# A change to a kernel

A Trainium2 kernel in Tile. Each change is traced through the code before it is run; then its result is given, and at the end why.

## The inputs

From the reference program:

~~~python
D_MODEL = 2048
BATCH = 1
SEQ = 256
DEPTH = 2
C_A = 512
H_B = 16
HEAD_DIM = 64
C_B = H_B * HEAD_DIM
C_C = 512
POOL_WINDOWS = (2, 4, 8, 16)
N_POOL_GROUPS = len(POOL_WINDOWS)
C_G = C_C // N_POOL_GROUPS
MIX_WIDTH = C_A + C_B + C_C
IN_WIDTH = 2 * C_A + 3 * C_B + C_C
CONV_WIDTH = 31
CONV_HALF = CONV_WIDTH // 2
DILATED_PATTERNS = ((128, 1), (512, 4), (2048, 16))
ATTN_BLOCK = 64
ROT_DIM = HEAD_DIM // 4
ROPE_THETA = 500000.0
FFN_HIDDEN = int(math.ceil((8 * D_MODEL / 3) / 256) * 256)
EPS = 1e-6
NEG = -1e30
kernel_name = "hybrid_conv_dilatedattn_pool_encoder"
_drawn_inputs = setup_inputs
def setup_inputs(seed: int = 0) -> dict:
    key = jax.random.key(seed)
    ks = jax.random.split(key, 20)
    f32 = jnp.float32
    def nrm(k, shape, scale):
        return jax.random.normal(k, shape, f32) * scale
    def gain(k, shape):
        return 1.0 + 0.05 * jax.random.normal(k, shape, f32)
    return {
        "x": jax.random.normal(ks[0], (BATCH, SEQ, D_MODEL), f32),
        "w_in": nrm(ks[1], (DEPTH, D_MODEL, IN_WIDTH), D_MODEL ** -0.5),
        "conv_w": nrm(ks[2], (DEPTH, CONV_WIDTH, C_A), CONV_WIDTH ** -0.5),
        "conv_b": nrm(ks[3], (DEPTH, C_A), 0.02),
        "conv_ln_g": gain(ks[4], (DEPTH, C_A)),
        "conv_ln_b": nrm(ks[5], (DEPTH, C_A), 0.02),
        "pool_w": nrm(ks[6], (DEPTH, N_POOL_GROUPS, C_G, C_G), C_G ** -0.5),
        "pool_scale": gain(ks[7], (DEPTH, C_C)),
        "g_mix": gain(ks[8], (DEPTH, MIX_WIDTH)),
        "w_out": nrm(ks[9], (DEPTH, MIX_WIDTH, D_MODEL), MIX_WIDTH ** -0.5),
        "g_pre_mix": gain(ks[10], (DEPTH, D_MODEL)),
        "g_post_mix": gain(ks[11], (DEPTH, D_MODEL)),
        "g_pre_ffn": gain(ks[12], (DEPTH, D_MODEL)),
        "g_post_ffn": gain(ks[13], (DEPTH, D_MODEL)),
        "w_gate": nrm(ks[14], (DEPTH, D_MODEL, FFN_HIDDEN), D_MODEL ** -0.5),
        "w_up": nrm(ks[15], (DEPTH, D_MODEL, FFN_HIDDEN), D_MODEL ** -0.5),
        "w_down": nrm(ks[16], (DEPTH, FFN_HIDDEN, D_MODEL), FFN_HIDDEN ** -0.5),
    }
def setup_inputs(seed=0):
    import zlib
    import numpy as np
    out = dict(_drawn_inputs(seed))
    spreads = {}
    factors = {'conv_ln_b': 4.083}
    for name, (base, spread) in spreads.items():
        noise = np.random.default_rng([zlib.crc32(name.encode()), seed]).standard_normal(out[name].shape)
        drawn = base * np.exp(spread * noise) if base else spread * noise
        out[name] = __import__('jax').numpy.asarray(drawn.astype(out[name].dtype))
    for name, factor in factors.items():
        out[name] = (out[name] * factor).astype(out[name].dtype)
    return out
~~~

## The kernel

This version passes the check below.

~~~python
from contextlib import ExitStack
import concourse.bass as bass
import concourse.tile as tile
from concourse import mybir
from concourse._compat import with_exitstack
F32 = mybir.dt.float32
F32R = mybir.dt.float32r
AF = mybir.ActivationFunctionType
ALU = mybir.AluOpType
AX = mybir.AxisListType
P = 128
S = 256
NT = S // P
D = 2048
KD = D // P
DEPTH = 2
C_A = 512
C_B = 1024
HALF_B = C_B // 2
HD = 64
ROT = 16
NHH = HALF_B // HD
FFN = 5632
CW = 31
CPAD = CW // 2
EPS = 1e-6
NB = 512
WIN_POOL = (2, 4, 8, 16)
LAG = 4
LEAD = 2
AHEAD = 3
RING = 8
RAW = 4
WARM = 2
@with_exitstack
def hybrid_encoder_kernel(
    ctx: ExitStack,
    tc: tile.TileContext,
    x, w_in, conv_w, conv_b, conv_ln_g, conv_ln_b, pool_w, pool_scale, g_mix,
    w_out, g_pre_mix, g_post_mix, g_pre_ffn, g_post_ffn, w_gate, w_up, w_down,
    c_ident, c_mask, c_rope, c_pool, out,
):
    nc = tc.nc
    ctx.enter_context(tc.manual_schedule())
    cst = ctx.enter_context(tc.tile_pool(name="cst", bufs=1))
    xp = ctx.enter_context(tc.tile_pool(name="xp", bufs=1))
    s4 = ctx.enter_context(tc.tile_pool(name="s4", bufs=23))
    s2 = ctx.enter_context(tc.tile_pool(name="s2", bufs=6))
    sm = ctx.enter_context(tc.tile_pool(name="sm", bufs=3))
    rawp = ctx.enter_context(tc.tile_pool(name="rawp", bufs=RAW))
    hlp = ctx.enter_context(tc.tile_pool(name="hlp", bufs=RING))
    acc0 = ctx.enter_context(tc.tile_pool(name="acc0", bufs=2, space=bass.MemoryType.PSUM))
    acc1 = ctx.enter_context(tc.tile_pool(name="acc1", bufs=2, space=bass.MemoryType.PSUM))
    trp = ctx.enter_context(tc.tile_pool(name="trp", bufs=2, space=bass.MemoryType.PSUM))
    scp = ctx.enter_context(tc.tile_pool(name="scp", bufs=1, space=bass.MemoryType.PSUM))
    pop = ctx.enter_context(tc.tile_pool(name="pop", bufs=1, space=bass.MemoryType.PSUM))
    accp = (acc0, acc1)
    class Job:
        def __init__(self, w, c0, kts, stat, done):
            self.w, self.c0, self.kts, self.stat, self.done = w, c0, kts, stat, done
            self.ps = [None, None]
    groups = []
    segments = []
    def add_jobs(jobs):
        for job in jobs:
            n = len(job.kts)
            for i in range(0, n, 2):
                groups.append((job, i))
    raw_t = {}
    hl_t = {}
    ptr = {"dma": 0, "prep": 0}
    def emit_dma(g):
        job, i = groups[g]
        k0 = job.kts[i][0]
        assert job.kts[i + 1][0] == k0 + 1
        t = rawp.tile([P, 2, NB], F32, tag="raw", name="raw")
        nc.sync.dma_start(
            t,
            job.w[k0 * P : (k0 + 2) * P, job.c0 : job.c0 + NB].rearrange(
                "(k p) n -> p k n", p=P
            ),
        )
        raw_t[g] = t
    def emit_prep(g):
        raw = raw_t.pop(g)
        hl = hlp.tile([P, 2, 2, NB], F32R, tag="hl", name="hl")
        if g == 0:
            nc.vector.tensor_copy(hl[:, 0], raw)
        else:
            nc.scalar.activation(hl[:, 0], raw, AF.Copy)
        hl_t[g] = hl
        lows.append((raw, hl))
    lows = []
    def flush_low():
        while lows:
            raw, hl = lows.pop(0)
            nc.vector.tensor_tensor(hl[:, 1], raw, hl[:, 0].bitcast(F32), ALU.subtract)
    def pump(limit, tail, low=True):
        pump_high(limit, tail)
        if low:
            flush_low()
    def pump_high(limit, tail):
        while ptr["prep"] < min(limit, len(groups)) and ptr["prep"] < tail + RING:
            while ptr["dma"] < min(ptr["prep"] + RAW, len(groups)):
                emit_dma(ptr["dma"])
                ptr["dma"] += 1
            emit_prep(ptr["prep"])
            ptr["prep"] += 1
    def emit_mm(g, t):
        job, i = groups[g]
        n = len(job.kts)
        if i == 0:
            job.ps[t] = accp[t].tile([P, NB], F32, tag=f"acc{t}", name=f"acc{t}")
        ps = job.ps[t]
        hl = hl_t[g]
        for j in range(2):
            xh, xl = job.stat(t, job.kts[i + j][1])
            first = i + j == 0
            last = i + j == n - 1
            nc.tensor.matmul(ps, xh, hl[:, 0, j], start=first, stop=False)
            nc.tensor.matmul(ps, xh, hl[:, 1, j], start=False, stop=False)
            nc.tensor.matmul(ps, xl, hl[:, 0, j], start=False, stop=last)
        if t == 1:
            hl_t.pop(g)
        if i + 2 >= n:
            job.ps[t] = None
            job.done(t, ps)
    tasks = []
    clock = {"step": 0}
    def spawn(gen, delay=0):
        tasks.append([clock["step"] + delay, gen])
    def run_tasks():
        i = 0
        while i < len(tasks):
            due, gen = tasks[i]
            if due <= clock["step"]:
                try:
                    w = next(gen)
                    tasks[i][0] = clock["step"] + (w or 1)
                except StopIteration:
                    tasks.pop(i)
                    continue
            i += 1
        clock["step"] += 1
    used = {}
    def tr_free():
        k = clock["step"]
        if used.get(k):
            return False
        used[k] = True
        return True
    def rsqrt_sum(ss, cols, name):
        part = None
        for c in range(cols - 1):
            new = sm.tile([P, 1], F32, tag="part", name="part")
            if part is None:
                nc.gpsimd.tensor_scalar(new, ss[:, c : c + 1], EPS, None, ALU.add)
            else:
                nc.gpsimd.tensor_scalar(new, ss[:, c : c + 1], part, None, ALU.add)
            part = new
        ms = sm.tile([P, 1], F32, tag="ms", name="ms")
        nc.gpsimd.tensor_scalar(
            ms, ss[:, cols - 1 : cols], EPS if part is None else part, None, ALU.add
        )
        rs = sm.tile([P, 1], F32, tag=name, name=name)
        nc.gpsimd.tensor_tensor(rs, ms, half_neg, ALU.pow)
        return rs
    def sumsq(dst, src, n):
        junk = sm.tile([P, NB], mybir.dt.bfloat16, tag="scratch", name="junk", bufs=1)
        nc.scalar.activation(junk, src, AF.Square, scale=n ** -0.5, accum_out=dst)
    def transpose4(srcs, dst, gcol):
        pst = trp.tile([P, 4, P], F32, tag="tr", name="tr")
        for j in range(4):
            nc.tensor.transpose(pst[:, j], srcs[j], ident)
        if gcol is None:
            nc.scalar.activation(dst[:, 0], pst, AF.Copy)
            nc.vector.tensor_tensor(dst[:, 1], pst, dst[:, 0].bitcast(F32), ALU.subtract)
        else:
            for j in range(4):
                g = gT[:, gcol + j : gcol + j + 1]
                nc.scalar.activation(dst[:, 0, j], pst[:, j], AF.Copy, scale=g)
            for j in range(4):
                g = gT[:, gcol + j : gcol + j + 1]
                nc.vector.scalar_tensor_tensor(
                    dst[:, 1, j], pst[:, j], g, dst[:, 0, j].bitcast(F32),
                    ALU.mult, ALU.subtract,
                )
    def blocks4(ap):
        return [ap[:, j * P : (j + 1) * P] for j in range(4)]
    def hl_tile(name):
        return s4.tile([P, 2, 4, P], F32R, tag="s4", name=name)
    def buf4(name, shape=(P, NT, NB)):
        return s4.tile(list(shape), F32, tag="s4", name=name)
    xT = {}
    yT = {}
    yB = {}
    fT = {}
    rs_in = {}
    def stat_of(store):
        def stat(t, k):
            tl = store[t, k // 4]
            return tl[:, 0, k % 4], tl[:, 1, k % 4]
        return stat
    def xT_first(t, b):
        d = hl_tile("xT")
        transpose4(blocks4(xt[t, b]), d, 4 * b)
        xT[t, b] = d
    outs = {}
    oss = {}
    gpost = {}
    def load_gain(src, l, dst):
        for h in range(2):
            g = s4.tile([P, 2, NB], F32, tag="s4", name="gain")
            nc.sync.dma_start(
                g, src[l, h * 1024 : (h + 1) * 1024].rearrange("(a n) -> a n", a=2)
                .partition_broadcast(P)
            )
            dst[h] = g
    def out_chunk_final(t, n):
        o = outs[n][:, t]
        if n == 0:
            oss[t] = sm.tile([P, 4], F32, tag=f"oss{t}", name="oss")
        sumsq(oss[t][:, n : n + 1], o, D)
        gain = gpost[n // 2][:, n % 2]
        if n < 2 + (t == 0):
            nc.gpsimd.tensor_tensor(o, o, gain, ALU.mult)
            scaled[t, n] = o
        elif n == 2:
            scaled[t, n] = o
        else:
            og = s2.tile([P, NB], F32, tag="s2", name="og")
            nc.vector.tensor_tensor(og, o, gain, ALU.mult)
            scaled[t, n] = og
    scaled = {}
    rs_post = {}
    def residual_scale(t):
        rs_post[t] = rsqrt_sum(oss[t], 4, f"rsp{t}")
    def late_gain():
        o = scaled[1, 2]
        nc.vector.tensor_tensor(o, o, gpost[1][:, 0], ALU.mult)
    def x_update(t, n):
        nc.vector.scalar_tensor_tensor(
            xt[t, n], scaled[t, n], rs_post[t], xt[t, n], ALU.mult, ALU.add
        )
    def x_store(t, n):
        nc.sync.dma_start(
            out[0, t * P : (t + 1) * P, n * NB : (n + 1) * NB], xt[t, n]
        )
    def xT_next(t, n, gcol):
        d = hl_tile("xT")
        transpose4(blocks4(xt[t, n]), d, gcol + 4 * n)
        xT[t, n] = d
    ssx = {}
    def pre_sumsq(t, ns):
        if 0 in ns:
            ssx[t] = sm.tile([P, 4], F32, tag="ssx", name="ssx")
        for n in ns:
            sumsq(ssx[t][:, n : n + 1], xt[t, n], D)
    def pre_scale(t):
        ss = ssx[t]
        rs_in[t] = rsqrt_sum(ss, 4, f"rsin{t}")
    def mixer_jobs(l):
        st = {}
        bc = {}
        def load_layer():
            st["base"] = clock["step"] - 8
            pq = s4.tile([P, 2, NB], F32, tag="s4", name="pq")
            psc = pq[:, 0]
            nc.sync.dma_start(psc, pool_scale[l].partition_broadcast(P))
            pw = pq[:, 1].rearrange("p (g d) -> p g d", g=4)
            nc.sync.dma_start(pw, pool_w[l].rearrange("g c d -> c g d"))
            bc.update(psc=psc, pw=pw, pm=[])
            yield 3
            for t in range(NT):
                m = s4.tile([P, 4, S], F32, tag="s4", name="pm")
                nc.sync.dma_start(m, c_pool[:, t * P : (t + 1) * P].rearrange("g p s -> p g s"))
                bc["pm"].append(m)
                yield 4
            yield 8
            lnp = s4.tile([P, 2, NB], F32, tag="s4", name="lnp")
            nc.sync.dma_start(lnp[:, 0], conv_ln_g[l].partition_broadcast(P))
            nc.sync.dma_start(lnp[:, 1], conv_ln_b[l].partition_broadcast(P))
            bc["lnp"] = lnp
        def gate_done(t, ps):
            if t == 0:
                st["sig"] = buf4("sig")
            nc.scalar.activation(st["sig"][:, t], ps, AF.Sigmoid, scale=rs_in[t])
        def a_done(t, ps):
            if t == 0:
                st["h"] = buf4("h")
                st["hT"] = buf4("hT", (P, 4, S))
            nc.vector.scalar_tensor_tensor(
                st["h"][:, t], ps, rs_in[t], st["sig"][:, t], ALU.mult, ALU.mult
            )
            spawn(a_transpose(t), 2)
        def a_transpose(t):
            pst = trp.tile([P, 4, P], F32, tag="tr", name="tr")
            for j in range(4):
                nc.tensor.transpose(pst[:, j], st["h"][:, t, j * P : (j + 1) * P], ident)
            nc.scalar.activation(
                st["hT"][:, :, t * P : (t + 1) * P], pst, AF.Copy
            )
            if t == NT - 1:
                spawn(conv_task(), 1)
            return
            yield
        def conv_task():
            acc = buf4("cacc", (P, 4, S))
            n = 0
            for k in [CPAD] + [k for k in range(CW) if k != CPAD]:
                lo, hi = max(0, CPAD - k), min(S, S + CPAD - k)
                for c in range(4):
                    w = cwT[:, c, l * CW + k : l * CW + k + 1]
                    src = st["hT"][:, c, lo + k - CPAD : hi + k - CPAD]
                    if k == CPAD:
                        b = gT[:, G_CB + l * 4 + c : G_CB + l * 4 + c + 1]
                        nc.vector.tensor_scalar(acc[:, c], src, w, b, ALU.mult, ALU.add)
                    else:
                        nc.vector.scalar_tensor_tensor(
                            acc[:, c, lo:hi], src, w, acc[:, c, lo:hi], ALU.mult, ALU.add
                        )
                    n += 1
                    if n % 7 in (0, 3):
                        yield
            yA = buf4("yA")
            st["yA"] = yA
            for t in range(NT):
                yield 2
                pst = trp.tile([P, 4, P], F32, tag="tr", name="tr")
                for c in range(4):
                    nc.tensor.transpose(pst[:, c], acc[:, c, t * P : (t + 1) * P], ident)
                yield
                bs = sm.tile([P, 6], F32, tag="bs", name="bs")
                nc.vector.bn_stats(bs, pst.rearrange("p a b -> p (a b)"))
                mv = sm.tile([P, 2], F32, tag="mv", name="mv")
                nc.vector.bn_aggr(mv, bs)
                ve = sm.tile([P, 1], F32, tag="ve", name="ve")
                nc.gpsimd.tensor_scalar(ve, mv[:, 1:2], EPS, None, ALU.add)
                rstd = sm.tile([P, 1], F32, tag="rstd", name="rstd")
                nc.gpsimd.tensor_tensor(rstd, ve, half_neg, ALU.pow)
                yield
                y = yA[:, t]
                nc.vector.tensor_scalar(
                    y, pst.rearrange("p a b -> p (a b)"), mv[:, 0:1], rstd,
                    ALU.subtract, ALU.mult,
                )
                nc.vector.tensor_tensor(y, y, bc["lnp"][:, 0], ALU.mult)
                nc.vector.tensor_tensor(y, y, bc["lnp"][:, 1], ALU.add)
            yield 1
            for t in range(NT):
                nc.scalar.activation(yA[:, t], yA[:, t], AF.Silu)
            for t in range(NT):
                y = yA[:, t]
                ss = sm.tile([P, 1], F32, tag="ssA", name="ssA")
                sumsq(ss, y, C_A)
                rs = rsqrt_sum(ss, 1, "rsA")
                yield
                nc.scalar.activation(y, y, AF.Copy, scale=rs)
                yield
                while not tr_free():
                    yield
                d = hl_tile("yTA")
                transpose4(blocks4(y), d, G_MX + l * KD)
                yT[t, 0] = d
        def pool_done(t, ps):
            if t == 0:
                st["u"] = buf4("u")
            nc.scalar.activation(st["u"][:, t], ps, AF.Copy, scale=rs_in[t])
            if t == NT - 1:
                spawn(pool_task(), 2)
        def pool_task():
            pT = buf4("pT", (P, 4, S))
            for hf in range(2):
                pst = trp.tile([P, 2, S], F32, tag="tr", name="tr")
                for gi in range(2):
                    g = 2 * hf + gi
                    for t in range(NT):
                        nc.tensor.matmul(
                            pst[:, gi], st["u"][:, t, g * P : (g + 1) * P],
                            bc["pm"][t][:, g], start=t == 0, stop=t == NT - 1,
                        )
                nc.scalar.activation(pT[:, 2 * hf : 2 * hf + 2], pst, AF.Copy)
                yield
            yC = buf4("yC")
            yield
            for t in range(NT):
                pst = trp.tile([P, 4, P], F32, tag="tr", name="tr")
                for g in range(4):
                    nc.tensor.matmul(
                        pst[:, g], pT[:, g, t * P : (t + 1) * P], bc["pw"][:, g],
                        start=True, stop=True,
                    )
                y = yC[:, t]
                nc.vector.tensor_tensor(
                    y, pst.rearrange("p a b -> p (a b)"), bc["psc"], ALU.mult
                )
                ss = sm.tile([P, 1], F32, tag="ssC", name="ssC")
                sumsq(ss, y, C_A)
                rs = rsqrt_sum(ss, 1, "rsC")
                yield 2
                nc.scalar.activation(y, y, AF.Copy, scale=rs)
                yield
            while clock["step"] < st["base"] + 62:
                yield
            for t in range(NT):
                while not tr_free():
                    yield
                d = hl_tile("yTC")
                transpose4(blocks4(yC[:, t]), d, G_MX + l * KD + 12)
                yT[t, 3] = d
                yield
        def qk_done(which, hf):
            def done(t, ps):
                if t == 0:
                    st[which, hf] = buf4(which)
                    st[which + "T", hf] = [
                        s4.tile([P, 4, S], F32R, tag="s4", name=which + "T") for _ in range(2)
                    ]
                z = st[which, hf][:, t]
                nc.scalar.activation(z, ps, AF.Copy, scale=rs_in[t])
                zr = z.rearrange("p (h e) -> p h e", e=HD)[:, :, :ROT]
                pr = ps.rearrange("p (h e) -> p h e", e=HD)[:, :, :ROT]
                tab = sm.tile([P, 2, NHH, ROT], F32, tag="scratch", name="rtmp", bufs=1)
                for c in range(2):
                    cb = rope[:, t, c].unsqueeze(1).to_broadcast([P, NHH, ROT])
                    nc.vector.scalar_tensor_tensor(
                        tab[:, c], pr, rs_in[t], cb, ALU.mult, ALU.mult
                    )
                hr = ROT // 2
                nc.vector.tensor_tensor(
                    zr[:, :, :hr], tab[:, 0, :, :hr], tab[:, 1, :, hr:], ALU.subtract
                )
                nc.vector.tensor_tensor(
                    zr[:, :, hr:], tab[:, 0, :, hr:], tab[:, 1, :, :hr], ALU.add
                )
                used[clock["step"] + 3] = True
                spawn(qk_transpose(which, hf, t), 3)
            return done
        def qk_transpose(which, hf, t):
            pst = trp.tile([P, 4, P], F32, tag="tr", name="tr")
            for j in range(4):
                nc.tensor.transpose(
                    pst[:, j], st[which, hf][:, t, j * P : (j + 1) * P], ident
                )
            hi, lo = (a[:, :, t * P : (t + 1) * P] for a in st[which + "T", hf])
            nc.scalar.activation(hi, pst, AF.Copy)
            nc.vector.tensor_tensor(lo, pst, hi.bitcast(F32), ALU.subtract)
            return
            yield
        def v_done(hf):
            def done(t, ps):
                if t == 0:
                    st["v", hf] = [
                        s4.tile([P, NHH, 2, HD], F32R, tag="s4", name="v") for _ in range(NT)
                    ]
                v = st["v", hf][t].rearrange("p (g e) c d -> p g e c d", e=2)
                pv = ps.rearrange("p (g e d) -> p g e d", e=2, d=HD)
                for e in range(2):
                    hi, lo = v[:, :, e, e], v[:, :, e, 1 - e]
                    nc.scalar.activation(hi, pv[:, :, e], AF.Copy, scale=rs_in[t])
                    nc.vector.scalar_tensor_tensor(
                        lo, pv[:, :, e], rs_in[t], hi.bitcast(F32), ALU.mult, ALU.subtract
                    )
            return done
        def head_task(hf, h):
            qT, kT, v = st["qT", hf], st["kT", hf], st["v", hf]
            pr, r0 = h // 2, (h % 2) * HD
            sc = scp.tile([P, NT, S], F32, tag="sc", name="sc")
            pt = s2.tile([P, NT, S], F32, tag="s2", name="pt")
            mx = sm.tile([P, NT], F32, tag="mx", name="mx")
            den = sm.tile([P, NT], F32, tag="den", name="den")
            for t in range(NT):
                for i, (a, b) in enumerate(((0, 0), (0, 1), (1, 0))):
                    nc.tensor.matmul(
                        sc[:, t], qT[a][r0 : r0 + HD, pr, t * P : (t + 1) * P],
                        kT[b][r0 : r0 + HD, pr], start=i == 0, stop=i == 2,
                    )
            for t in range(NT):
                nc.vector.tensor_tensor_reduce(
                    pt[:, t], sc[:, t], mask[:, (1 - t) * P : (1 - t) * P + S], 1.0, -3.0e38, ALU.add, ALU.max,
                    accum_out=mx[:, t : t + 1],
                )
            nmx = sm.tile([P, NT], F32, tag="nmx", name="nmx")
            nc.gpsimd.tensor_scalar(nmx, mx, -(HD ** -0.5), None, ALU.mult)
            yield
            for t in range(NT):
                nc.scalar.activation(
                    pt[:, t], pt[:, t], AF.Exp, bias=nmx[:, t : t + 1], scale=HD ** -0.5,
                    accum_out=den[:, t : t + 1],
                )
            yield
            rden = sm.tile([P, NT], F32, tag="rden", name="rden")
            nc.vector.reciprocal(rden, den)
            for t in range(NT):
                nc.vector.tensor_scalar(pt[:, t], pt[:, t], rden[:, t : t + 1], None, ALU.mult)
            yield 2
            while not tr_free():
                yield
            pst = trp.tile([P, NT, S], F32, tag="tr", name="tr")
            for kt in range(NT):
                for t in range(NT):
                    nc.tensor.transpose(
                        pst[:, kt, t * P : (t + 1) * P], pt[:, t, kt * P : (kt + 1) * P], ident
                    )
            pT = [s2.tile([P, NT, S], F32R, tag="s2", name="pT") for _ in range(2)]
            nc.scalar.activation(pT[0], pst, AF.Copy)
            nc.vector.tensor_tensor(pT[1], pst, pT[0].bitcast(F32), ALU.subtract)
            yield 2
            if h % 2 == 0:
                st["po", hf] = pop.tile([P, 2, S], F32, tag="po", name="po")
            po = st["po", hf]
            n = 0
            for kt in range(NT):
                vv = v[kt][:, h].rearrange("p c d -> p (c d)")
                for b in range(2):
                    nc.tensor.matmul(
                        po[:, h % 2], vv, pT[b][:, kt], start=n == 0, stop=n == 3,
                    )
                    n += 1
            e = h % 2
            r, r2 = slice(e * HD, (e + 1) * HD), slice((1 - e) * HD, (2 - e) * HD)
            if e == 0:
                st["yv", hf] = s2.tile([P, 2, S], F32, tag="s2", name="yv")
            yv = st["yv", hf]
            nc.scalar.activation(yv[r, 1], po[r2, e], AF.Copy)
            nc.vector.tensor_tensor(yv[r, 0], po[r, e], yv[r, 1], ALU.add)
            if h % 2 == 0:
                return
            if pr == 0:
                yB[hf] = [s4.tile([P, 4, S], F32R, tag="s4", name="yB") for _ in range(2)]
            hi, lo = yB[hf]
            col = G_MX + l * KD + 4 + 4 * hf + pr
            sq = sq_acc
            if (hf, pr) != (0, 0):
                sq = s2.tile([P, S], F32, tag="s2", name="sq")
            y, g = yv[:, 0], gT[:, col : col + 1]
            nc.scalar.activation(hi[:, pr], y, AF.Copy, scale=g)
            nc.scalar.activation(sq, y, AF.Square)
            nc.vector.scalar_tensor_tensor(
                lo[:, pr], y, g, hi[:, pr].bitcast(F32), ALU.mult, ALU.subtract
            )
            if sq is not sq_acc:
                nc.gpsimd.tensor_tensor(sq_acc, sq_acc, sq, ALU.add)
            if hf == 1 and pr == 3:
                yield 2
                ssb = scp.tile([P, NT], F32, tag="sc", name="ssb")
                for t in range(NT):
                    nc.tensor.matmul(
                        ssb[:, t : t + 1], sq_acc[:, t * P : (t + 1) * P], ones,
                        start=True, stop=True,
                    )
                ms = sm.tile([P, NT], F32, tag="msb", name="msb")
                nc.vector.tensor_scalar(ms, ssb, 1.0 / C_B, EPS, ALU.mult, ALU.add)
                rs = sm.tile([P, NT], F32, tag="rsb", name="rsb")
                nc.gpsimd.tensor_tensor(
                    rs, ms, half_neg.to_broadcast([P, NT]), ALU.pow
                )
                for t in range(NT):
                    rs_b[t] = rs[:, t : t + 1]
        rs_b = {}
        def attn_task(hf, pace):
            for h in range(NHH):
                spawn(head_task(hf, h))
                yield pace[h % len(pace)]
        def v_last(hf, pace):
            base = v_done(hf)
            def done(t, ps):
                base(t, ps)
                if t == NT - 1:
                    spawn(attn_task(hf, pace), 1)
            return done
        def k_last(hf, pace):
            base = qk_done("k", hf)
            def done(t, ps):
                base(t, ps)
                if t == NT - 1:
                    spawn(attn_task(hf, pace), 5)
            return done
        kin = [(k, k) for k in range(KD)]
        sx = stat_of(xT)
        q0, k0, v0, p0 = 1024, 2048, 3072, 4096
        wl = w_in[l]
        jobs = [
            Job(wl, C_A, kin, sx, gate_done),
            Job(wl, 0, kin, sx, a_done),
            Job(wl, p0, kin, sx, pool_done),
            Job(wl, q0, kin, sx, qk_done("q", 0)),
            Job(wl, k0, kin, sx, qk_done("k", 0)),
            Job(wl, v0, kin, sx, v_last(0, (2,))),
            Job(wl, q0 + HALF_B, kin, sx, qk_done("q", 1)),
            Job(wl, k0 + HALF_B, kin, sx, k_last(1, (1, 2))),
            Job(wl, v0 + HALF_B, kin, sx, v_done(1)),
        ]
        def sy(t, k):
            if 4 <= k < 12:
                hi, lo = (a[:, k % 4, t * P : (t + 1) * P] for a in yB[k // 4 - 1])
                return hi, lo
            tl = yT[t, k // 4]
            return tl[:, 0, k % 4], tl[:, 1, k % 4]
        def ac_done(n):
            def done(t, ps):
                if t == 0:
                    outs[n] = buf4("out")
                nc.scalar.activation(outs[n][:, t], ps, AF.Copy)
            return done
        def b_done(n):
            def done(t, ps):
                o = outs[n][:, t]
                nc.vector.scalar_tensor_tensor(o, ps, rs_b[t], o, ALU.mult, ALU.add)
                out_chunk_final(t, n)
            return done
        ac = [(k, k) for k in (12, 13, 14, 15, 0, 1, 2, 3)]
        bb = [(k, k) for k in range(4, 12)]
        for n in range(4):
            jobs.append(Job(w_out[l], n * NB, ac, sy, ac_done(n)))
        for n in range(4):
            jobs.append(Job(w_out[l], n * NB, bb, sy, b_done(n)))
        return jobs, load_layer
    def ffn_jobs(l):
        sx = stat_of(xT)
        kin = [(k, k) for k in range(KD)]
        sg = {}
        jobs = []
        parts = ((0, 1, 2, 3), (4, 5, 6, 7), (8, 9, 10))
        def gate_done(t, ps):
            sg[t] = s2.tile([P, NB], F32, tag="s2", name="sg")
            nc.scalar.activation(sg[t], ps, AF.Silu, scale=rs_in[t])
        def up_done(c):
            def done(t, ps):
                f = sg.pop(t)
                nc.vector.scalar_tensor_tensor(f, ps, rs_in[t], f, ALU.mult, ALU.mult)
                def tr():
                    d = hl_tile("fT")
                    transpose4(blocks4(f), d, None)
                    fT[t, c] = d
                    return
                    yield
                spawn(tr(), 1)
            return done
        def stat_f(c0):
            def stat(t, k):
                tl = fT[t, c0 + k // 4]
                return tl[:, 0, k % 4], tl[:, 1, k % 4]
            return stat
        def down_done(pi, n):
            def done(t, ps):
                if pi == 0 and t == 0:
                    outs[n] = buf4("out")
                o = outs[n][:, t]
                if pi == 0:
                    nc.scalar.activation(o, ps, AF.Copy)
                else:
                    nc.vector.tensor_tensor(o, ps, o, ALU.add)
                if pi == len(parts) - 1:
                    out_chunk_final(t, n)
            return done
        for pi, cs in enumerate(parts):
            for c in cs:
                jobs.append(Job(w_gate[l], c * NB, kin, sx, gate_done))
                jobs.append(Job(w_up[l], c * NB, kin, sx, up_done(c)))
            kts = [(cs[0] * 4 + k, k) for k in range(4 * len(cs))]
            for n in range(4):
                jobs.append(Job(w_down[l], n * NB, kts, stat_f(cs[0]), down_done(pi, n)))
        return jobs
    G_MX, G_CB = KD, KD + DEPTH * KD
    G_FF = G_CB + DEPTH * 4
    G_PM = G_FF + DEPTH * KD
    NG = G_PM + (DEPTH - 1) * KD
    seg_info = []
    for l in range(DEPTH):
        jobs, load_layer = mixer_jobs(l)
        a = len(groups)
        add_jobs(jobs)
        seg_info.append((a, len(groups), load_layer, (g_post_mix, l), G_FF + l * KD))
        a = len(groups)
        add_jobs(ffn_jobs(l))
        nxt = G_PM + l * KD if l + 1 < DEPTH else None
        seg_info.append((a, len(groups), None, (g_post_ffn, l), nxt))
    warm = s2.tile([P, NB], F32, tag="s2", name="warm")
    nc.vector.memset(warm, 0.0)
    one3 = cst.tile([P, 3], F32, name="one3")
    tbl, half_neg, ones = (one3[:, i : i + 1] for i in range(3))
    nc.gpsimd.memset(tbl, 0.0)
    nc.scalar.activation(tbl, tbl, AF.Sigmoid)
    wps = scp.tile([P, NB], F32, tag="sc", name="wps")
    for i in range(WARM):
        nc.tensor.matmul(wps, warm[:, :P], warm, start=True, stop=True)
    nc.gpsimd.memset(half_neg, -0.5)
    nc.gpsimd.memset(ones, 1.0)
    sq_acc = cst.tile([P, S], F32, name="sq_acc")
    xt = {}
    for t in range(NT):
        for n in range(4):
            xt[t, n] = xp.tile([P, NB], F32, tag=f"x{t}{n}", name=f"x{t}{n}")
    def load_x(t, n):
        nc.sync.dma_start(
            xt[t, n], x[0, t * P : (t + 1) * P, n * NB : (n + 1) * NB]
        )
    ident = cst.tile([P, P], F32, name="ident")
    g0row = s2.tile([P, P], F32, tag="s2", name="g0row")
    nc.sync.dma_start(ident, c_ident)
    nc.scalar.dma_start(g0row[:KD], g_pre_mix[0].rearrange("(k p) -> k p", p=P))
    for n in range(4):
        for t in range(NT):
            load_x(t, n)
            g = 2 * n + t
            if g < RAW:
                emit_dma(g)
    ptr["dma"] = RAW
    gT = cst.tile([P, NG], F32, name="gT")
    cwT = cst.tile([P, 4, DEPTH * CW], F32, name="cwT")
    mask = cst.tile([P, 3 * P], F32, name="mask")
    rope = cst.tile([P, NT, 2, ROT], F32, name="rope")
    def setup_gains():
        pst = trp.tile([P, 4, P], F32, tag="tr", name="tr")
        nc.tensor.transpose(pst[:, 0, :KD], g0row[:KD], ident[:KD, :KD])
        nc.vector.tensor_copy(gT[:, :KD], pst[:, 0, :KD])
    rows = {}
    def load_setup():
        grow = s2.tile([P, P], F32, tag="s2", name="grow")
        cwrow = s2.tile([P, C_A], F32, tag="s2", name="cwrow")
        nc.sync.dma_start(grow[: DEPTH * KD], g_mix.rearrange("l (k p) -> (l k) p", p=P))
        nc.sync.dma_start(
            grow[DEPTH * KD : DEPTH * (KD + 4)], conv_b.rearrange("l (k p) -> (l k) p", p=P)
        )
        r = DEPTH * (KD + 4)
        nc.sync.dma_start(
            grow[r : r + DEPTH * KD], g_pre_ffn.rearrange("l (k p) -> (l k) p", p=P)
        )
        r += DEPTH * KD
        nc.sync.dma_start(
            grow[r : NG - KD], g_pre_mix[1:].rearrange("l (k p) -> (l k) p", p=P)
        )
        nc.sync.dma_start(cwrow[: DEPTH * CW], conv_w.rearrange("l k c -> (l k) c"))
        nc.sync.dma_start(rope, c_rope.rearrange("(t p) c r -> p t c r", p=P))
        nc.sync.dma_start(mask, c_mask)
        rows.update(grow=grow, cwrow=cwrow)
    def setup_rest():
        grow = rows["grow"]
        m = NG - KD
        pst = trp.tile([P, 4, P], F32, tag="tr", name="tr")
        nc.tensor.transpose(pst[:, 0, :m], grow[:m], ident[:m, :m])
        nc.vector.tensor_copy(gT[:, KD:NG], pst[:, 0, :m])
    def setup_conv():
        cwrow = rows["cwrow"]
        pst = trp.tile([P, 4, P], F32, tag="tr", name="tr")
        n = DEPTH * CW
        for c in range(4):
            nc.tensor.transpose(pst[:, c, :n], cwrow[:n, c * P : (c + 1) * P], ident[:n, :n])
        nc.vector.tensor_copy(cwT, pst[:, :, :n])
    setup_gains()
    def trailing(s, n, first_seg):
        if s >= n:
            return s - LEAD - LAG
        if s >= n - LEAD:
            return n - LEAD - LAG - 1
        if first_seg:
            return s - (1 if s < 12 else LAG)
        return s - LAG
    col = None
    for si, (g0, g1, load_layer, post, pre) in enumerate(seg_info):
        n = g1 - g0
        first_seg = si == 0
        last_seg = si == len(seg_info) - 1
        p1 = g0
        end = n + LEAD + LAG
        if first_seg:
            pump(g0 + 1, g0)
            xT_first(0, 0)
            xT_first(1, 0)
            pump(g0 + 2, g0)
        for s in range(end):
            t0 = g0 + s
            t1 = g0 + trailing(s, n, first_seg)
            if 7 <= s < n - 1:
                pump(t0 + 1 + AHEAD, p1)
            if s == n - 22:
                load_gain(*post, gpost)
            if not last_seg:
                if s == end - 1:
                    pump(g1 + 5, p1, low=False)
            if not first_seg and s in (3, 5, 7, 9):
                xT_next(1, (s - 3) // 2, col)
            if s < n:
                emit_mm(t0, 0)
            if s == n - 1:
                residual_scale(0)
            while p1 < g1 and p1 <= t1:
                emit_mm(p1, 1)
                p1 += 1
            if not last_seg and s == n + 2:
                xT_next(0, 0, pre)
                xT_next(0, 1, pre)
            if last_seg:
                if s == n - 1:
                    for c in range(4):
                        x_update(0, c)
                        x_store(0, c)
                if s == end - 1:
                    late_gain()
                    residual_scale(1)
                    for c in range(4):
                        x_update(1, c)
                        x_store(1, c)
            else:
                if s == n - 1:
                    pump(g1 + 2, p1)
                    x_update(0, 0)
                    x_update(0, 1)
                if s == n:
                    x_update(0, 2)
                    nc.scalar.activation(tbl, tbl, AF.Sigmoid if si % 2 else AF.Silu)
                    pump(g1 + 3, p1)
                if s == n + 1:
                    x_update(0, 3)
                if s == n + 2:
                    pump(g1 + 4, p1)
                if s == end - 1:
                    residual_scale(1)
            if first_seg:
                if s < 6:
                    xT_first(s % 2, s // 2 + 1)
                    pump(t0 + 3, p1)
                if s == 6:
                    pump(t0 + 4, p1)
                if s == 1:
                    load_setup()
                if s == 8:
                    setup_rest()
                if s == 10:
                    setup_conv()
                if s == 6:
                    pre_sumsq(0, range(4))
                    pre_scale(0)
                if s == 7:
                    pre_sumsq(1, range(4))
                    pre_scale(1)
            else:
                if s == 0:
                    flush_low()
                    x_update(1, 0)
                if s in (0, 2):
                    xT_next(0, 2 + s // 2, col)
                if s == 5:
                    late_gain()
                if s in (4, 6, 8):
                    x_update(1, s // 2 - 1)
                if s < 7:
                    pump(t0 + 1 + AHEAD, p1)
                if s < 4:
                    pre_sumsq(0, (s,))
                if s == 3:
                    pre_scale(0)
                if s in (5, 6, 8, 9):
                    pre_sumsq(1, (s - 5 - s // 8,))
                if s == 9:
                    pre_scale(1)
            if load_layer is not None and s == 8:
                spawn(load_layer())
            run_tasks()
        col = pre
    assert not tasks
_INS = ["x", "w_in", "conv_w", "conv_b", "conv_ln_g", "conv_ln_b", "pool_w", "pool_scale",
        "g_mix", "w_out", "g_pre_mix", "g_post_mix", "g_pre_ffn", "g_post_ffn", "w_gate",
        "w_up", "w_down"]
_OUTS = [((1, 256, 2048), "float32")]
def _constants():
    import numpy as np
    ident = np.eye(P, dtype=np.float32)
    pos = np.arange(S)
    d = np.arange(-P, S)[None, :] - np.arange(P)[:, None]
    cnt = (np.abs(d) <= 64).astype(np.int64) + (d % 4 == 0) + (d % 16 == 0)
    mask = np.where(cnt > 0, 8.0 * np.log(np.maximum(cnt, 1)), -1e30).astype(np.float32)
    half = ROT // 2
    inv = np.float32(500000.0) ** (-np.arange(0, ROT, 2, dtype=np.float32) / np.float32(ROT))
    ang = (pos.astype(np.float32)[:, None] * inv.astype(np.float32)[None, :]).astype(np.float32)
    rope = np.zeros((S, 2, ROT), np.float32)
    for i, f in enumerate((np.cos, np.sin)):
        rope[:, i, :half] = f(ang)
        rope[:, i, half:] = f(ang)
    pool = np.zeros((4, S, S), np.float32)
    for g, win in enumerate(WIN_POOL):
        for q in range(S):
            lo, hi = max(q - win // 2, 0), min(q + win - win // 2, S)
            pool[g, lo:hi, q] = 1.0 / (hi - lo)
            pool[g, q, q] -= 1.0
    return {"c_ident": ident, "c_mask": mask, "c_rope": rope, "c_pool": pool}
def kernel(**inputs):
    import numpy as _np
    import concourse.bacc as _bacc
    import concourse.tile as _tile
    from concourse import mybir as _mybir
    from concourse.bass_utils import run_bass_kernel_spmd as _run
    nc = _bacc.Bacc("TRN2", target_bir_lowering=False, num_devices=1)
    arrays, args = {}, []
    feeds = [(name, inputs[name]) for name in _INS] + list(_constants().items())
    for name, value in feeds:
        a = _np.ascontiguousarray(value)
        arrays[f"in_{name}_dram"] = a
        args.append(nc.dram_tensor(f"in_{name}_dram", a.shape, _mybir.dt.from_np(a.dtype), kind="ExternalInput").ap())
    for i, (shape, dtype) in enumerate(_OUTS):
        dt = _mybir.dt.from_np(_np.dtype(dtype))
        args.append(nc.dram_tensor(f"out_{i}_dram", shape, dt, kind="ExternalOutput").ap())
    with _tile.TileContext(nc) as tc:
        hybrid_encoder_kernel(tc, *args)
    r = _run(nc, [arrays], core_ids=[0])
    return r.results[0]["out_0_dram"]
~~~

## The check

Each version is built for the chip and then run in the instruction-level simulator with its race detector on. The run must end, and the outputs must be finite and agree with the reference within bounds. A version can fail by a data race, a semaphore race, a deadlock, NaN or inf, wrong values, a read of memory that it has not written, or a refusal by the build. The simulator fills memory that was never written with NaN and refuses most reads of bytes that still belong to an earlier tile. Tile gives a tile its slot at its first write; tiles of one tag take their slots in the order in which the code first writes them, while other ready work may be reordered; a deadlock over slots is found when the kernel is built.

## Change 1, to the kernel above

~~~diff
--- before.py
+++ after.py
@@ -31,7 +31,7 @@
 AHEAD = 3
 RING = 8
 RAW = 4
-WARM = 2
+WARM = 3
 @with_exitstack
 def hybrid_encoder_kernel(
     ctx: ExitStack,
@@ -159,17 +159,19 @@
                 nc.gpsimd.tensor_scalar(new, ss[:, c : c + 1], part, None, ALU.add)
             part = new
         ms = sm.tile([P, 1], F32, tag="ms", name="ms")
-        nc.gpsimd.tensor_scalar(
-            ms, ss[:, cols - 1 : cols], EPS if part is None else part, None, ALU.add
-        )
+        last = ss[:, cols - 1 : cols]
+        if part is None:
+            nc.gpsimd.tensor_scalar(ms, last, EPS, None, ALU.add)
+        else:
+            nc.scalar.activation(ms, last, AF.Identity, bias=part)
         rs = sm.tile([P, 1], F32, tag=name, name=name)
         nc.gpsimd.tensor_tensor(rs, ms, half_neg, ALU.pow)
         return rs
     def sumsq(dst, src, n):
         junk = sm.tile([P, NB], mybir.dt.bfloat16, tag="scratch", name="junk", bufs=1)
         nc.scalar.activation(junk, src, AF.Square, scale=n ** -0.5, accum_out=dst)
-    def transpose4(srcs, dst, gcol):
-        pst = trp.tile([P, 4, P], F32, tag="tr", name="tr")
+    def transpose4(srcs, dst, gcol, pool=trp, tag="tr"):
+        pst = pool.tile([P, 4, P], F32, tag=tag, name="tr")
         for j in range(4):
             nc.tensor.transpose(pst[:, j], srcs[j], ident)
         if gcol is None:
@@ -248,7 +250,8 @@
         )
     def xT_next(t, n, gcol):
         d = hl_tile("xT")
-        transpose4(blocks4(xt[t, n]), d, gcol + 4 * n)
+        where = {(1, 0): (scp, "sc"), (1, 1): (pop, "po")}.get((t, n), (trp, "tr"))
+        transpose4(blocks4(xt[t, n]), d, gcol + 4 * n, *where)
         xT[t, n] = d
     ssx = {}
     def pre_sumsq(t, ns):
@@ -463,6 +466,7 @@
                     )
             return done
         def head_task(hf, h):
+            gap = 1
             qT, kT, v = st["qT", hf], st["kT", hf], st["v", hf]
             pr, r0 = h // 2, (h % 2) * HD
             sc = scp.tile([P, NT, S], F32, tag="sc", name="sc")
@@ -493,7 +497,7 @@
             nc.vector.reciprocal(rden, den)
             for t in range(NT):
                 nc.vector.tensor_scalar(pt[:, t], pt[:, t], rden[:, t : t + 1], None, ALU.mult)
-            yield 2
+            yield gap
             while not tr_free():
                 yield
             pst = trp.tile([P, NT, S], F32, tag="tr", name="tr")
@@ -505,34 +509,36 @@
             pT = [s2.tile([P, NT, S], F32R, tag="s2", name="pT") for _ in range(2)]
             nc.scalar.activation(pT[0], pst, AF.Copy)
             nc.vector.tensor_tensor(pT[1], pst, pT[0].bitcast(F32), ALU.subtract)
-            yield 2
+            yield gap
             if h % 2 == 0:
                 st["po", hf] = pop.tile([P, 2, S], F32, tag="po", name="po")
-            po = st["po", hf]
+            po = st["po", hf][:, h % 2]
             n = 0
             for kt in range(NT):
                 vv = v[kt][:, h].rearrange("p c d -> p (c d)")
                 for b in range(2):
                     nc.tensor.matmul(
-                        po[:, h % 2], vv, pT[b][:, kt], start=n == 0, stop=n == 3,
+                        po, vv, pT[b][:, kt], start=n == 0, stop=n == 3,
                     )
                     n += 1
+            yield
             e = h % 2
             r, r2 = slice(e * HD, (e + 1) * HD), slice((1 - e) * HD, (2 - e) * HD)
             if e == 0:
-                st["yv", hf] = s2.tile([P, 2, S], F32, tag="s2", name="yv")
+                st["yv", hf] = pt
             yv = st["yv", hf]
-            nc.scalar.activation(yv[r, 1], po[r2, e], AF.Copy)
-            nc.vector.tensor_tensor(yv[r, 0], po[r, e], yv[r, 1], ALU.add)
+            nc.scalar.activation(yv[r, 1], po[r2], AF.Copy)
+            nc.vector.tensor_tensor(yv[r, 0], po[r], yv[r, 1], ALU.add)
             if h % 2 == 0:
                 return
+            yield
             if pr == 0:
                 yB[hf] = [s4.tile([P, 4, S], F32R, tag="s4", name="yB") for _ in range(2)]
             hi, lo = yB[hf]
             col = G_MX + l * KD + 4 + 4 * hf + pr
             sq = sq_acc
             if (hf, pr) != (0, 0):
-                sq = s2.tile([P, S], F32, tag="s2", name="sq")
+                sq = yv[:, 1]
             y, g = yv[:, 0], gT[:, col : col + 1]
             nc.scalar.activation(hi[:, pr], y, AF.Copy, scale=g)
             nc.scalar.activation(sq, y, AF.Square)
@@ -542,7 +548,7 @@
             if sq is not sq_acc:
                 nc.gpsimd.tensor_tensor(sq_acc, sq_acc, sq, ALU.add)
             if hf == 1 and pr == 3:
-                yield 2
+                yield
                 ssb = scp.tile([P, NT], F32, tag="sc", name="ssb")
                 for t in range(NT):
                     nc.tensor.matmul(
@@ -574,7 +580,7 @@
             def done(t, ps):
                 base(t, ps)
                 if t == NT - 1:
-                    spawn(attn_task(hf, pace), 5)
+                    spawn(attn_task(hf, pace), 4)
             return done
         kin = [(k, k) for k in range(KD)]
         sx = stat_of(xT)
@@ -767,7 +773,6 @@
         if first_seg:
             pump(g0 + 1, g0)
             xT_first(0, 0)
-            xT_first(1, 0)
             pump(g0 + 2, g0)
         for s in range(end):
             t0 = g0 + s
@@ -818,6 +823,8 @@
                 if s == end - 1:
                     residual_scale(1)
             if first_seg:
+                if s == 0:
+                    xT_first(1, 0)
                 if s < 6:
                     xT_first(s % 2, s // 2 + 1)
                     pump(t0 + 3, p1)
@@ -841,10 +848,10 @@
                     x_update(1, 0)
                 if s in (0, 2):
                     xT_next(0, 2 + s // 2, col)
-                if s == 5:
+                if s == 4:
                     late_gain()
-                if s in (4, 6, 8):
-                    x_update(1, s // 2 - 1)
+                if s in (3, 5, 7):
+                    x_update(1, s // 2)
                 if s < 7:
                     pump(t0 + 1 + AHEAD, p1)
                 if s < 4:
~~~

### Trace

1. The hunks in diff order:
   - `WARM` goes from 2 to 3: one more matmul into `wps` (tag "sc").
   - `rsqrt_sum` makes its last add a ScalarE Identity with `bias=part` when `cols` > 1.
   - `transpose4` takes a pool and tag. `xT_next` sends (1,0) to "sc" and (1,1) to "po".
   - `head_task`: two waits of 2 become `gap` = 1, and a yield separates the `po` matmuls from their reads. `yv` becomes the even head's `pt`, `sq` becomes `yv[:, 1]`, a yield precedes the finish, and the wait before `ssb` drops to 1.
   - `k_last` delay goes from 5 to 4.
   - `xT_first(1, 0)` moves into step 0.
   - `late_gain` moves to s=4, `x_update(1, 1..3)` to s=3, 5, 7.

2. `WARM`: each `wps` matmul has `start=True, stop=True` and reads `warm`, which the memset filled. Nothing reads the result, so this closes.

3. `rsqrt_sum`: with `cols`=4, three `part` tiles fill three slots. `ms = Identity(last + part)` is the same sum. The Trainium skill gives ACTIVATE as func(scale*in+bias) with [128,1] pointer operands, so `part` [P,1] F32 in SBUF is legal. Could GpSimd and ScalarE wait on each other? GpSimd waits for the earlier `sumsq`, ScalarE for the earlier `part`, then GpSimd's pow for `ms`. Every wait points backward in the code, so there is no cycle. `cols`=1 keeps the old form.

4. `xT_next` into "sc" and "po": [P,4,P] F32 is 2048 B per partition, one bank, the size those tags already hold. Calls fall at s=3 and s=5 of segments 1 to 3. Could an attention tile still be live? The last is `ssb`, whose step is worked out below.

5. Head timing, in mixer steps. A mixer has 9·8+8·4 = 104 groups, and t=1 trails by 4. `v0` (groups 40..47) finishes t=1 at s=51, so `attn_task(0)` starts at 52 and heads begin at T=52,54,...,66. Each tries its transpose at T+3. `qk_done` reserves 58, 62, 66, 70. `pool_task`, earlier in `tasks`, finds 62 taken and uses 63 and 64. `conv_task` starts at 22 and has 35 yields, reaching 57. Its norm steps end at 65, Silu is at 66, and its transposes are at 68 and, 70 being taken, 71. So the head transposes are 55, 57, 59, 61, 65, 67, 69, 72.

6. `po` has one slot. Can a new even head's `po` be written while an older one still has reads to come in code order? Matmuls come one step after the transpose, and reads one step after that. hf=0: `po` is first written at 56, 60, 66, 70. The odd heads' reads are at 59, 63, 69, 74. Each read precedes the next first write; the write after 74 is hf=1's.

7. hf=1: `k1` (groups 56..63) finishes t=1 at s=67, so attention starts at 71. T=71,72,74,75,77,78,80,81, transposes 74,75,77,78,80,81,83,84, `po` first writes 75,78,81,84. Odd reads fall at 77,80,83,86. Hf=0's last read at 74 precedes 75. The slot order holds.

8. Does head 0's `po` matmul at 75 find `v[1]`? `v1` covers groups 64..71, and t=1 finishes at s=75. `emit_mm(p1, 1)` calls `v_done` before `run_tasks()` in the same step. There is no step to spare, but the write comes first. `qT` and `kT` are complete at 70 from `qk_transpose`, one step before the first score matmul at 71.

9. At 76, head 0 reads `po[:, 0]` and head 1 issues `start=True` on `po[:, 1]`. Head 0 stands earlier in `tasks`, so its reads are traced first. The skill says `first_mm` clears bits and not data, and half 0's group is finished. Both halves are one tile, so the tracked bank dependency orders the read against the matmul.

10. `yv = pt`: `pt[:, :]` is last read as scores by the transposes, at least two steps before `yv[r, 1]` is written. Even heads write rows 0..63 of both halves and odd heads rows 64..127, so `y = yv[:, 0]` is complete at the finish. `st["yv", hf]` is replaced only when the next even head reaches its read step: hf=0 sets at 57, 61, 67, 71 against odd fetches at 59, 63, 69, 74; hf=1 sets at 76, 79, 82, 85 against 77, 80, 83, 86. No odd head fetches the wrong one.

11. `sq = yv[:, 1]`: the add into `yv[r, 0]` consumed that half earlier. Square then overwrites all 128 rows and GpSimd adds them to `sq_acc`. For (0,0), `sq_acc` is written directly.

12. Does holding the even `pt` overrun six "s2" slots? Step 66: `pt` of heads 4, 5, 6, 7 is 4; head 4's `pT` pair ends before head 7 begins. Step 67: head 5's `pt` ends with its transposes before its `pT` pair is written, giving 3+2. Step 74: hf=0 head 6, hf=1 heads 0, 1, 2, plus head 0's pair is 6. Step 77: heads 0, 2, 3, 4 plus a pair is 6. Step 80: heads 2, 4, 5, 6 and a pair is again 6. The removed `yv` and `sq` tiles pay for it, and every release precedes the seventh first write.

13. "s4": `yB[0]` is now first written at 60 instead of 61. Live at 60: 8 `xT`, `qT`/`kT`/`v` of hf=0 (6), `q` and its `qT` pair (3), `cacc`, `yC`, `lnp` (3), then `yB` (2): 22. `yA` arrives at 61 and makes 23, the limit. At 66 the `kT` pair may wait for hf=0 head 7's score matmuls, later in code. Those run on TensorE and need `sc`, freed by head 6's reduce at 64, not the waiting ScalarE or VectorE writes. No cycle forms.

14. Consumers: head 7 finishes at 87, `ssb` at 88. hf=1's `yB` is first read by group 90, and `rs_b` by `b_done` at 91. The mixer runs to step 109, so step 4's question closes: no head is live at the next segment's s=3.

15. `xT_first(1, 0)` at s=0: t=1 trails by 1, so group 0 for t=1 comes at s=1, after the write. `xT_first(1, 1)` at s=1 precedes group 2's t=1 use at s=3.

16. `x_update(1, 1)` at 3 precedes `xT_next(1, 1)` at 5. `late_gain` at 4 precedes `x_update(1, 2)` at 5, before its transpose at 7, and `x_update(1, 3)` at 7 precedes 9. `pre_sumsq(1, ...)` at 5, 6, 8, 9 reads updated chunks.

17. Nothing found leads to a failure. The riskiest new access is the `po` matmul reading `v[1]` at step 75, closed by `emit_mm(p1, 1)` standing before `run_tasks()`. Next is "s2" reaching exactly six. The forecast is that the version passes.

Verdict before the run: it passes the check (chance of passing: 86 in 100).

### Result

The version passed the check. It also gave the right result on a Trainium2 chip.

## Why change 1 passed

A near version deadlocked:

~~~text
DeadlockException: Deadlock detected!
Tile pT_2084 (needed by I-2086, InstTensorTensor from kernel.py::511) is waiting for a slot of tag 's2' of pool 's2' (bufs=6); all of that tag's slots are held by pT_2083, pt_1605, pt_1768, pt_1843, pt_1955, pt_2037.
Tile raw_2134 (needed by I-2135, InstDMACopy from kernel.py::77) is waiting for a slot of tag 'raw' (without tag= or offset=, a tile's tag is its name) of pool 'rawp' (bufs=4); all of that tag's slots are held by raw_1968, raw_1999, raw_2050, raw_2089.
[cut]
~~~

From that version to this one:

~~~diff
--- before.py
+++ after.py
@@ -467,5 +467,5 @@
             return done
         def head_task(hf, h):
-            gap = 2 - hf
+            gap = 1
             qT, kT, v = st["qT", hf], st["kT", hf], st["v", hf]
             pr, r0 = h // 2, (h % 2) * HD
~~~

The place that decides is tag "s2", six slots. An even head's `pt` now lives on through `st["yv", hf] = pt` until the odd head's finish, and `yield gap` decides how late that finish comes.

With `gap = 1`, hf=0 heads transpose at steps 55, 57, 59, 61, 65, 67, 69, 72. Head 3 finishes at 64, so head 2's `pt` is gone before head 4 writes its `pT` pair at 65. In code order hf=0 alone never passes five; beside hf=1 the peak is exactly six, at 74, 77 and 80.

The near version's `gap = 2 - hf` gives hf=0 a gap of 2. Heads 3 and 4 then transpose at 65 and 67, and head 3 finishes at 69. At 67 the `pt` of heads 2, 4, 5, 6 and 7 plus `pT[0]` fill six slots, and the `pT[1]` subtract waits: the message's `InstTensorTensor`, five `pt` and one `pT`. The message gives no head numbers, so that match is likely.

Head 2's release needs later VectorE work. Head 5's transposes stand behind head 4's `po` matmuls on TensorE, which need `pT[1]`. The `raw` wait is likely a consequence. The slot rule comes from the code's `bufs=6`, the first-write rule and the message.

The trace in hindsight. The forecast was right. Step 12 decided it, on the schedule of steps 5 and 7: it found six slots at 74, 77 and 80, and at 67 3+2, because head 5's `pt` ends with its transposes; head 2's `pt` had already been released at 64, which the step does not say. Recounting the transposes, the `po` writes, the 104 groups, the "s4" total of 22 then 23, and the yields of `conv_task` gives the same values. 

Step 17 put the `v[1]` read first and "s2" second; the near run shows that "s2" breaks when the hf=0 gap is one step longer. It leaves the hf=1 `v[1]` read where it was, so it does not test that read. The pass settles the open doubt of step 13, the `kT` pair waiting at 66 for head 7's score matmuls. The chip run, reported separately, gave the right result.

To carry over. When a tile is kept alive to replace another one, recount its tag's live slots at every first write with the real step numbers, including turns lost to `tr_free()`. For a seventh tile, check whether its release stands behind the waiting instruction on the same engine queues.
